# A change to a kernel

A Trainium2 kernel in Tile for eight cores. Each change is traced through the code before it is run; then its result is given, and at the end why.

## The inputs

From the reference program:

~~~python
D_MODEL = 1024
BATCH = 1
SEQ = 2048
DEPTH = 1
GRID_W = 64
CTX_LEN = 256
EPS = 1e-6
HGRN_HEADS = 4
HGRN_DK = 128
HGRN_DV = 128
HGRN_W = HGRN_HEADS * HGRN_DK
HGRN_VW = HGRN_HEADS * HGRN_DV
HGRN_CHUNK = 64
SGU_HEADS = 4
SGU_HEAD_DIM = 128
SGU_W = SGU_HEADS * SGU_HEAD_DIM
SGU_CHUNK = 128
ROWS_PER_CHUNK = SGU_CHUNK // GRID_W
MIX_W = HGRN_VW + SGU_W
IN_W = 3 * HGRN_W + 2 * HGRN_VW + 2 * SGU_W
SPLIT_POINTS = (HGRN_W, 2 * HGRN_W, 3 * HGRN_W, 3 * HGRN_W + HGRN_VW,
                3 * HGRN_W + 2 * HGRN_VW, 3 * HGRN_W + 2 * HGRN_VW + SGU_W)
N_GROUPS = 4
EXPERTS_PER_GROUP = 8
N_EXPERTS = N_GROUPS * EXPERTS_PER_GROUP
TOP_K = 2
D_EXPERT = 512
MOE_BLOCK = 128
kernel_name = 'hybrid_hgrn2_sgu_hmoe_dit'
_first_inputs = setup_float32
_narrow_inputs = setup_float32
~~~

The reference program's inputs, by name, type and shape, before any split over the cores:

~~~text
x: bfloat16 [1, 2048, 1024]
c: bfloat16 [1, 1024]
ctx: bfloat16 [1, 256, 1024]
c_ctx: bfloat16 [1024]
norm1: bfloat16 [1, 1024]
norm2: bfloat16 [1, 1024]
w_mod: bfloat16 [1, 1024, 6144]
b_mod: bfloat16 [1, 6144]
w_in: bfloat16 [1, 1024, 3584]
lb_logits: bfloat16 [1, 2, 512]
hgrn_norm: bfloat16 [1, 512]
sgu_norm: bfloat16 [1, 512]
sgu_w: bfloat16 [1, 4, 128, 128]
sgu_b: bfloat16 [1, 4, 128]
w_out: bfloat16 [1, 1024, 1024]
w_group: bfloat16 [1, 1024, 4]
b_group: bfloat16 [1, 4]
w_router: bfloat16 [1, 1024, 32]
b_router: bfloat16 [1, 32]
w_gate: bfloat16 [1, 32, 1024, 512]
w_up: bfloat16 [1, 32, 1024, 512]
w_down: bfloat16 [1, 32, 512, 1024]
final_norm: bfloat16 [1024]
~~~

## The kernel

This version passes the check below. Parts that the changes do not touch are left out, as marked.

~~~python
import numpy as np
import ml_dtypes
import concourse.bass as bass
import concourse.tile as tile
from concourse import mybir
from concourse.libnrt import PhysicalAddress, get_dma_mask_from_physical, logical_to_physical_core_id
from concourse.kernels.custom_comms.mesh import tile_mesh_allgather_device, tile_mesh_alltoall_device
BF = mybir.dt.bfloat16
F32 = mybir.dt.float32
I32 = mybir.dt.int32
U32 = mybir.dt.uint32
U16 = mybir.dt.uint16
ALU = mybir.AluOpType
ACT = mybir.ActivationFunctionType
RG = [list(range(8))]
EPS = 1e-6
CAP = 384
NB = CAP // 128
PAIR = 64
HALF = CAP // 2
LIMIT_E, LIMIT_H, LIMIT_P = CAP, HALF, PAIR
NL = 13
BLOCKS = [[(3 * e + b, 128 * b, 128) for b in range(3)] for e in range(3)] + \
    [[(9, 0, 128), (10, 128, 64), (11, HALF, 128), (12, HALF + 128, 64)]]
N_EXP = 32
ROUND128 = 1.5 * 2.0 ** 30
from concourse.dve_ops import TENSOR_MUL_SAT
ALL = ("core_a", "core_b", "hbm")
def input_shard_spec():
    return {
        "x": (None, ALL, None),
        "w_gate": (None, None, None, None),
    }
def _consts():
# ... lines 35 to 38 left out
    A = ((ch_t == ch_i) & (t <= i)).astype(np.float32) - ((ch_t == ch_i) & (t % 64 <= 31)).astype(np.float32)
    lim = np.where(ch_i < 3, 64 * (ch_i + 1) + 31, 255)
    KT = ((t > i) & (t <= lim)).astype(np.float32)
    r = [64 * m + 31 for m in range(4)]
    G = np.stack([(np.arange(n) <= r[m]) for m in range(4)], 1).astype(np.float32)
    tt = np.arange(n)
    D = np.stack([(tt > r[0]) & (tt <= r[1]), (tt > r[1]) & (tt <= r[2]), (tt > r[2]) & (tt <= r[3]),
# ... lines 46 to 53 left out
    def add(name, a):
        nonlocal off
        a = np.asarray(a, np.float32)
        assert a.shape[0] == 128
        cols[name] = (off, a.shape[1])
        off += a.shape[1]
        parts.append(a)
# ... lines 61 to 94 left out
def kernel(tc, ins, outs):
# ... lines 96 to 104 left out
    V, S, G_, T = nc.vector, nc.scalar, nc.gpsimd, nc.tensor
    H = nc.dram_tensor("h2_all", [2048, 1024], BF)
    with tc.sbuf_pool(name="base", bufs=1) as base, tc.psum_pool(name="psum", bufs=8) as psp, \
            tc.sbuf_pool(name="wts", bufs=12) as wp:
        def ps(dt=F32):
            return psp.tile([128, 512 if dt == F32 else 1024], dt, name="bank", tag="bank")
        def chunk(k):
            return wp.tile([128, k, 4096 // k], BF, name="wchunk", tag="wchunk")
        cb = base.tile([128, cnp.shape[1]], BF, name="cb")
        def C(name, lo=0, n=None):
            o, w = cols[name]
            return cb[:, o + lo:o + (w if n is None else lo + n)]
        tc.keep_in_program_order(S.preload_act_table_set("exp_and_others"))
        SY = mybir.DependencyInfo(mybir.DependencyClass.Sync, mybir.DependencyReason.DATA)
        chain = []
        def ld(out, in_, w=3, after=None):
            d = nc.sync.dma_start(out=out, in_=in_)
            if len(chain) >= w:
                tc.add_manual_dep(d.ins, chain[-w].ins.name, SY, reason="pace")
            if after is not None:
                tc.add_manual_dep(d.ins, after.ins.name, SY, reason="after")
            chain.append(d)
            return d
        x_sb = base.tile([128, 2, 1024], BF, name="x_sb")
        zt = base.tile([128, 256], BF, name="zt")
        G_.memset(zt[:], 0.0)
        pg = base.tile([128, 4], BF, name="pg")
        epst = base.tile([128, 1], F32, name="epst")
        V.memset(epst[:], EPS)
        malls = {nm: base.tile([128, 8, 2 * nj], F32, name="mall" + nm) for nm, nj in (("a", 2), ("b", 4))}
        rcv = base.tile([128, 8, 2, 66], BF, name="rcv")
        rcv2 = base.tile([128, 2, 8, 64], BF, name="rcv2")
        idr = base.tile([128, 8, 8], BF, name="idr")
        bvec = base.tile([128, 5, 8], BF, name="bvec")
        from contextlib import ExitStack
        late_stack = ExitStack()
        with tc.sbuf_pool(name="pa", bufs=1) as pa:
            zs = ExitStack()
            pz = zs.enter_context(tc.sbuf_pool(name="pz", bufs=1))
            rows = pa.tile([128, 128], BF, name="rows")
            rowc = pa.tile([16, 128], BF, name="rowc")
            ctx_sb = pz.tile([128, 2, 1024], BF, name="ctx_sb")
            wma = wp.tile([128, 8, 256], BF, name="wma", tag="wchunk")
            wcx = pz.tile([128, 8, 320], BF, name="wcx")
# ... lines 149 to 162 left out
            ET = mybir.EngineType
# ... lines 164 to 168 left out
            def xch(i, out_, in_, **kw):
                n = cc.remote_dma_broadcast_einops(out_, in_, remote_sem=cc.sems[i], **kw)
                cc.wait_inc(cc.sems[i], n, acquire=[out_])
# ... lines 172 to 174 left out
            def idle0(n):
                for _ in range(n):
                    T.matmul(w0[:, 0:128], C("I"), C("I"), start=True, stop=True)
            idle0(13)
            sg = pa.tile([128, 16], F32, name="sg")
            S.activation(sg[:], rC[:, 0:16], ACT.Tanh, scale=0.5)
            sil = pa.tile([128, 2, 8], BF, name="sil")
            silt = pa.tile([128, 16], F32, name="silt")
# ... lines 183 to 185 left out
            mod = pa.tile([128, 2, 48], F32, name="mod")
            def modsend(nm, w, nj):
                mps = ps()
                for j in range(nj):
                    for k in range(8):
                        T.matmul(mps[:, 2 * j:2 * j + 2], w[:, k, j * 128:(j + 1) * 128], sil[:, :, k],
                                 start=(k == 0), stop=(k == 7))
                mloc = pa.tile([128, 2 * nj], F32, name="mloc" + nm)
                V.tensor_copy(mloc[:], mps[:, 0:2 * nj])
                xch("ab".index(nm), malls[nm][:], mloc[:], repeat="R p f -> S p R f")
            def modrecv(nm, nj, b0):
                for a in range(2):
                    V.tensor_tensor(mod[:, a, b0:b0 + 8 * nj].rearrange("p (r j) -> p r j", r=8),
                                    malls[nm][:].rearrange("p r (j a) -> p a r j", a=2)[:, a],
                                    vec[:, 48 + b0:48 + b0 + 8 * nj].rearrange("p (r j) -> p r j", r=8), ALU.add)
# ... lines 201 to 205 left out
            vec = pa.tile([128, 96], F32, name="vec")
            V.tensor_copy(vec[:], rT[:, 0:96])
            h1T = pa.tile([128, 8, 256], BF, name="h1T")
            hcT = pz.tile([128, 8, 256], BF, name="hcT")
            A1 = pa.tile([128, 2, 8], F32, name="A1")
            hh = nc.sync.snap(pid // 2)
            eh = nc.sync.snap(pid % 2)
            W = {}
            def ldw(nm, src, w=3):
                W[nm] = chunk(8)
                for k in range(0, 8, 4):
                    ld(W[nm][:, k:k + 4], src[:, k:k + 4], w=w)
# ... lines 218 to 225 left out
            wsg = pa.tile([128, 4, 128], BF, name="wsg")
            bsg = pa.tile([128, 4, 128], BF, name="bsg")
            wr = base.tile([128, 8, 36], BF, name="wr")
            brow = base.tile([1, 36], BF, name="brow")
# ... lines 230 to 236 left out
            ]
            def ldw_small(nm, src):
                W[nm] = chunk(8)
                for k in range(0, 8, 4):
                    ld(W[nm][:, k:k + 4], src[:, k:k + 4])
                    if small:
                        ld(*small.pop(0), w=4)
# ... lines 244 to 250 left out
            def rms(src, ncol, tag):
                ssq = pa.tile([128, 1], F32, name="ssq" + tag)
                junk = pa.tile([128, 1024], BF, name="junk", tag="junk", bufs=1)
                S.activation(junk[:, 0:ncol], src, ACT.Square, scale=ncol ** -0.5, accum_out=ssq[:])
                r = pa.tile([128, 1], F32, name="rst" + tag)
                S.activation(r[:], ssq[:], ACT.Ln, bias=epst[:])
                S.activation(r[:], r[:], ACT.Exp, scale=-0.5)
                return r
            def norm1a(nm, src):
                xn = pz.tile([128, 2, 1024], BF, name="xn", tag="xn", bufs=1)
                for t in range(2):
                    r = rms(src[:, t], 1024, f"n1{nm}{t}")
                    V.tensor_scalar(xn[:, t], src[:, t], r[:], None, ALU.mult)
                return xn
            def norm1t(xn, fill=0):
                tps = [ps(BF) for k2 in range(2)]
                for t in range(2):
                    for k in range(8):
                        o = k % 4 * 256 + t * 128
                        T.transpose(tps[k // 4][:, o:o + 128], xn[:, t, k * 128:(k + 1) * 128], C("I"))
                    if t == 0:
                        idle0(fill)
                return tps
            def norm1b(tps, dst, a):
                for kk in range(4):
                    for k2 in range(2):
                        k = k2 * 4 + kk
                        tp = tps[k2]
                        if k2 == 0:
                            V.tensor_scalar(dst[:, k], tp[:, kk * 256:(kk + 1) * 256], A1[:, a, k:k + 1],
                                            mod[:, a, k:k + 1], ALU.mult, ALU.add)
                        else:
                            S.activation(dst[:, k], tp[:, kk * 256:(kk + 1) * 256], ACT.Identity,
                                         scale=A1[:, a, k:k + 1], bias=mod[:, a, k:k + 1])
# ... lines 285 to 289 left out
            def log_gates(zps, lf, lk, n):
                ab = pz.tile([128, 512], F32, name="ab", tag="ab", bufs=2)
                S.activation(ab[:, 0:n], zps, ACT.Abs)
                S.activation(ab[:, 0:n], ab[:, 0:n], ACT.Exp, scale=-1.0)
                S.activation(ab[:, 0:n], ab[:, 0:n], ACT.Ln, bias=1.0)
                V.scalar_tensor_tensor(lf, zps, 0.0, ab[:, 0:n], ALU.min, ALU.subtract)
                V.tensor_tensor(lk, lf, zps, ALU.subtract)
            lf = pz.tile([128, 2, 2, 512], BF, name="lf")
            lk = pz.tile([128, 2, 2, 512], BF, name="lk")
            def zmm(d, t):
                z = ps()
                for k in range(8):
                    T.matmul(z[:], h1T[:, k, t * 128:(t + 1) * 128], W["zf" if d == 0 else "zb"][:, k],
                             start=(k == 0), stop=(k == 7))
                return z
# ... lines 305 to 312 left out
            vt = pa.tile([128, 2, 512], BF, name="vt")
            vz = pz.tile([128, 2, 4, 2, 128], BF, name="vz")
            G_.memset(vz[:].rearrange("p a b c d -> p (a b c d)"), 0.0)
            for t in range(2):
                z = ps()
                for k in range(8):
                    T.matmul(z[:], h1T[:, k, t * 128:(t + 1) * 128], W["i"][:, k], start=(k == 0), stop=(k == 7))
                S.copy(vt[:, t], z[:])
                for hf in range(2):
                    sl = slice(hf * 64, hf * 64 + 64)
                    V.tensor_copy(vz[sl, t, :, hf, :], vt[sl, t].rearrange("p (h e) -> p h e", h=4))
            lfc = pz.tile([128, 2, 256], BF, name="lfc")
            lkc = pz.tile([128, 2, 256], BF, name="lkc")
            ic = pz.tile([128, 2, 64], BF, name="ic")
# ... lines 327 to 335 left out
            sgq = pa.tile([128, 2], F32, name="sgq")
            def vmm(t):
                z = ps()
                for k in range(8):
                    T.matmul(z[:], h1T[:, k, t * 128:(t + 1) * 128], W["v"][:, k], start=(k == 0), stop=(k == 7))
                V.tensor_copy(vraw[:, t], z[:])
            gp = ps()
            first = True
            for d in range(2):
                for h in range(4):
                    for t in range(2):
                        T.matmul(gp[:, (d * 4 + h) * 8:(d * 4 + h + 1) * 8], lf[:, d, t, h * 128:(h + 1) * 128],
                                 C(f"C{d}{t}"), start=first, stop=(d == 1 and h == 3 and t == 1), skip_group_check=True)
                        first = False
            gx = pa.tile([128, 2, 4, 8], F32, name="gx")
            S.activation(gx[:].rearrange("p a b c -> p (a b c)"), gp[:, 0:64], ACT.Exp)
            kt = pz.tile([128, 2, 2, 512], BF, name="kt")
            for d in range(2):
                for t in range(2):
                    kp = ps()
                    srcs = [t] if (t == 1) == (d == 0) else [0, 1]
                    for n, a in enumerate(srcs):
                        T.matmul(kp[:], C(f"KT{d}{a}{t}"), lf[:, d, a], start=(n == 0), stop=False)
# ... lines 359 to 361 left out
            ktc = pz.tile([128, 2, 256], BF, name="ktc")
            for t in range(2):
                kp = ps()
                for d in range(2):
                    cs = slice(d * 128, d * 128 + 128)
                    ot = kp[:, cs]
                    T.matmul(ot, C("GT" if d == 0 else "LT"), lfc[:, t, cs], start=(d == 0), stop=False, skip_group_check=True)
                    if (d == 0 and t == 0) or (d == 1 and t == 1):
                        T.matmul(ot, C("ONE"), lfc[:, 1 - t, cs], start=False, stop=False, skip_group_check=True)
                    T.matmul(ot, C("I"), lkc[:, t, cs], start=False, stop=(d == 1), skip_group_check=True)
# ... lines 372 to 378 left out
            st = pz.tile([128, 2, 8, 64], F32, name="st")
# ... lines 380 to 382 left out
            spt = pa.tile([128, 2, 4, 3, 128], BF, name="spt")
            snd = pz.tile([128, 8, 2, 66], BF, name="snd")
            for d in range(2):
                for h in range(4):
                    up = ps()
                    for t in range(2):
                        T.matmul(up[:, t * 256:(t + 1) * 256], kt[:, d, t, h * 128:(h + 1) * 128],
                                 vz[:, t, h].rearrange("p a b -> p (a b)"), start=True, stop=True)
                    ph = (lambda n: n) if d == 0 else (lambda n: 3 - n)
                    pool = (d, h) in ((0, 1), (1, 0))
                    if pool:
                        us = pz.tile([128, 512], F32, name="ab", tag="ab", bufs=2)
                        S.copy(us[:], up[:])
                        up = us
                    u = lambda n: up[:, ph(n) * 128:(ph(n) + 1) * 128]
                    so = snd[:, 2 * h:2 * h + 2, d, 0:64]
                    sv = spt[:, d, h]
                    if pool:
                        G_.tensor_copy(sv[:, 0], u(0))
                        two = lambda a: a.rearrange("p (a b) -> p a b", a=2)
                        for n in (1, 2, 3):
                            o_ = two(sv[:, n]) if n < 3 else so
                            G_.tensor_tensor(o_, two(sv[:, n - 1]), gx[:, d, h, 3 + n:4 + n].unsqueeze(2).to_broadcast([128, 2, 64]),
                                             ALU.mult)
                            G_.tensor_tensor(o_, o_, two(u(n)), ALU.add)
                        continue
                    S.copy(sv[:, 0], u(0))
                    for n in (1, 2):
                        V.scalar_tensor_tensor(sv[:, n], sv[:, n - 1], gx[:, d, h, 3 + n:4 + n], u(n), ALU.mult, ALU.add)
# ... lines 412 to 420 left out
            for e2 in range(2):
                V.tensor_copy(snd[:].rearrange("p (h e) d f -> p e d h f", e=2)[:, e2, :, :, 64:66].bitcast(F32)[:, :, :, 0],
                              gx[:, :, :, 7])
            fl = lambda a: a.rearrange("p r d f -> p r (d f)")
            xch(2, fl(rcv[:]), fl(snd[:]), rearrange="R P S F -> S P R F")
            bg = pa.tile([128, 1024], BF, name="bg")
            b1 = pa.tile([128, 1024], BF, name="b1")
            b2 = pa.tile([128, 1024], BF, name="b2")
            def brow_(v, dst, copy=None):
                for n in range(2):
                    bp = ps()
                    for kk in range(4):
                        T.matmul(bp[:, kk * 128:(kk + 1) * 128],
                                 bvec[:, v, n * 4 + kk:n * 4 + kk + 1].to_broadcast([128, 128]), C("I"), start=True, stop=True)
                    (copy or S.copy)(dst[:, n * 512:(n + 1) * 512], bp[:])
            qT = pa.tile([128, 4, 256], BF, name="qT")
            E = pa.tile([128, 2, 4, 2, 2, 128], BF, name="E")
            qd = pa.tile([128, 2, 4, 256], BF, name="qd")
            qc = pa.tile([128, 2, 4, 256], BF, name="qc")
            def factors(d):
                for h in range(4):
                    ep = ps()
                    hs = slice(h * 128, h * 128 + 128)
                    for t in range(2):
                        T.matmul(ep[:, t * 256:(t + 1) * 256], lf[:, d, t, hs], C(f"AA{d}"), start=(t == 0), stop=False,
                                 skip_group_check=True)
                        T.matmul(ep[:, t * 256 + 128:(t + 1) * 256], lk[:, d, t, hs], C("I"), start=False, stop=(t == 1),
                                 skip_group_check=True)
                    S.activation(E[:, d, h].rearrange("p a b c -> p (a b c)"), ep[:], ACT.Exp)
            factors(0)
            for h2_ in range(2):
# ... lines 452 to 458 left out
                if h2_ == 0:
                    brow_(0, bg)
            def scale_wo(eng, n, kk):
                eng.tensor_tensor(wo[n][:, kk:kk + 2], wo[n][:, kk:kk + 2],
                                  bg[:, n * 512:(n + 1) * 512].unsqueeze(1).to_broadcast([128, 2, 512]), ALU.mult)
            for kk in (4, 6):
# ... lines 465 to 473 left out
            for sp_ in sps:
                S.copy(sp_[:].rearrange("p (a b) -> p a b", a=2), zt[:].unsqueeze(1).to_broadcast([128, 2, 256]))
            ups = []
            for h2_ in range(2):
# ... lines 478 to 484 left out
            for t in range(2):
                S.activation(gv[:, t], vraw[:, t], ACT.Gelu_apprx_tanh)
                jq = pa.tile([128, 1024], BF, name="junk", tag="junk", bufs=1)
                S.activation(jq[:, 0:512], gv[:, t], ACT.Square, scale=512 ** -0.5, accum_out=sgq[:, t:t + 1])
            for h2_ in range(2):
                S.activation(gu[:, h2_ * 2:h2_ * 2 + 2].rearrange("p a b -> p (a b)"), ups[h2_][:], ACT.Gelu_apprx_tanh)
            dcy = lambda r, d: rcv[:, r, d, 64:66].bitcast(F32)
            for r in range(7):
                V.scalar_tensor_tensor(st[:, 0, r + 1], st[:, 0, r], dcy(r, 0), rcv[:, r, 0, 0:64], ALU.mult, ALU.add)
                q = 7 - r
                V.scalar_tensor_tensor(st[:, 1, q - 1], st[:, 1, q], dcy(q, 1), rcv[:, q, 1, 0:64], ALU.mult, ALU.add)
            snd2 = pz.tile([128, 8, 2, 64], BF, name="snd2")
            V.tensor_copy(snd2[:].rearrange("p r d e -> p d r e"), st[:])
            xch(3, rcv2[:], snd2[:], rearrange="R P S d e -> S P d R e")
            sc = pa.tile([128, 2, 2, 4, 128], BF, name="sc")
            for d in range(2):
                for t in range(2):
                    sp_ = sps[2 * d + t]
                    for h in range(4):
                        for a in range(4):
                            hi = (a % 2 == 1) == (d == 0)
                            c0 = (a // 2) * 64 + (a % 2) * 32 if hi else (a // 2) * 64
                            n = 32 if hi else 64
                            T.matmul(sp_[32 * a:32 * a + 32, h * 128 + c0:h * 128 + c0 + n],
                                     E[:, d, h, t, 1, 32 * a:32 * a + 32],
                                     qd[:, d, h, t * 128 + c0:t * 128 + c0 + n],
                                     start=False, stop=(h == 3 and a == 3), skip_group_check=True,
                                     tile_position=(0, 32 * a))
                    V.tensor_tensor(sc[:, d, t], sp_[:].rearrange("p (a b) -> p a b", a=4),
# ... lines 514 to 519 left out
            WE = []
            def load_expert(e, after=None, later=0):
# ... lines 522 to 526 left out
                for t_, nm in ((g_, "w_gate"), (u_, "w_up"), (d_, "w_down")):
                    kk = t_.shape[1]
                    src = ins[nm][0, bass.ds(ex, 1)].rearrange("e (k p) f -> p e k f", p=128)
                    for hf in range(2):
                        sl = slice(hf * kk // 2, (hf + 1) * kk // 2)
                        if e < 2 or t_ is d_:
                            todo.append((t_[:, sl].unsqueeze(1), src[:, :, sl]))
                        else:
                            fs = slice(hf * 256, hf * 256 + 256)
                            todo.append((t_[:, :, fs].unsqueeze(1), src[:, :, :, fs]))
                if e >= 2:
                    todo[1], todo[2] = todo[2], todo[1]
                for i, a in enumerate(todo[:6 - later]):
                    ld(*a, w=3 if e < 2 and i + e > 1 else 2, after=after)
                WE.append((g_, u_, d_))
                return todo[6 - later:]
# ... lines 543 to 549 left out
            x2 = pr.tile([128, 2, 1024], BF, name="x2")
            bc = pr.tile([128, 2, 1024], BF, name="bc")
            h2 = pr.tile([128, 2, 1024], BF, name="h2")
            h2T = pr.tile([128, 2, 8, 128], BF, name="h2T")
            wst = pl.tile([128, 4, 128], BF, name="wst")
            tp = ps(BF)
            for h in range(4):
                T.transpose(tp[:, h * 128:(h + 1) * 128], wsg[:, h], C("I"))
            V.tensor_copy(wst[:].rearrange("p a b -> p (a b)"), tp[:, 0:512])
            sgl = pa.tile([128, 4, 256], BF, name="sgl")
            hgain = pa.tile([128, 4], F32, name="hgain")
# ... lines 561 to 564 left out
            for nm in ("g",):
                for h2_ in range(2):
# ... lines 567 to 572 left out
                    if True:
                        th = pl.tile([128, 512], BF, name="th", tag="th", bufs=2)
                        S.activation(th[:], qp[:], ACT.Tanh, scale=0.5)
                        tg = pl.tile([128, 512], BF, name="tg", tag="tg", bufs=2)
                        V.scalar_tensor_tensor(tg[:], th[:], 1.0, qp[:], ALU.add, ALU.mult)
                        for hh_ in range(2):
                            h = h2_ * 2 + hh_
                            V.tensor_scalar(sgl[:, h], tg[:, hh_ * 256:(hh_ + 1) * 256], hgain[:, h:h + 1], None, ALU.mult)
            tc.keep_in_program_order(S.preload_act_table_set("natural_log_exp_and_others"))
            mixT = pl.tile([128, 8, 256], BF, name="mixT")
            S.activation(sgq[:], sgq[:], ACT.Ln, bias=epst[:])
# ... lines 584 to 589 left out
            for h in range(4):
# ... lines 591 to 597 left out
                for n in range(1, 4):
                    for d in range(2):
                        c_ = n if d == 0 else 3 - n
                        mm.append((op[:, c_ * 64:(c_ + 1) * 64], spt[:, d, h, n - 1], qd[:, d, h, c_ * 64:(c_ + 1) * 64]))
                for d in range(2):
# ... lines 603 to 605 left out
                o2 = pl.tile([128, 256], BF, name="o2", tag="o2", bufs=4)
# ... lines 607 to 612 left out
            lnv = pl.tile([128, 4, 256], F32, name="lno")
            rro = pl.tile([128, 4, 256], BF, name="rro")
# ... lines 615 to 618 left out
            for t in range(2):
                for h in range(4):
                    mx = pl.tile([128, 128], BF, name="mx", tag="mx", bufs=4)
# ... lines 622 to 624 left out
            for h in range(4):
                t1 = pl.tile([128, 256], BF, name="t1o", tag="t1o", bufs=2)
# ... lines 627 to 640 left out
            rn = [pl.tile([128, 1], F32, name=f"rn2{t}") for t in range(2)]
            sq2 = [pl.tile([128, 2], F32, name=f"sq2{t}") for t in range(2)]
            hms = [[pl.tile([128, 512], F32, name=f"hm{t}{n}") for n in range(2)] for t in range(2)]
            def norm2_sq(t, n):
                jq = pa.tile([128, 1024], BF, name="junk", tag="junk", bufs=1)
                S.activation(jq[:, 0:512], xos[t][n][:], ACT.Square, scale=1 / 32, accum_out=sq2[t][:, n:n + 1])
                V.tensor_tensor(hms[t][n][:], xos[t][n][:], b1[:, n * 512:(n + 1) * 512], ALU.mult)
                if n == 0:
                    V.tensor_scalar(rn[t][:], sq2[t][:, 0:1], EPS, None, ALU.add)
            def norm2_r(t):
                S.activation(rn[t][:], sq2[t][:, 1:2], ACT.Ln, bias=rn[t][:])
                S.activation(rn[t][:], rn[t][:], ACT.Exp, scale=-0.5)
            def norm2_h(t, n):
                ns = slice(n * 512, n * 512 + 512)
                V.scalar_tensor_tensor(h2[:, t, ns], hms[t][n][:], rn[t][:], b2[:, ns], ALU.mult, ALU.add)
# ... lines 656 to 666 left out
        def gather_h(t):
            return cc.remote_dma_broadcast_einops(H[t * 1024:(t + 1) * 1024, :], h2[:, t], remote_sem=cc.sems[5],
                                                  repeat="R p f -> S (R p) f")
        hinc = gather_h(0)
        with tc.sbuf_pool(name="pb", bufs=1, reuse_waits="tile") as pb:
            iox = pb.tile([128, 128, 8], BF, name="iox")
            hix = pb.tile([128, NL, 16], BF, name="hix")
# ... lines 674 to 676 left out
            fld = pb.tile([128, 3, 16], BF, name="fld")
# ... lines 678 to 680 left out
            idl = pb.tile([128, 2, 2, 2], BF, name="idl")
            wgt = pb.tile([128, 2, 2], F32, name="wgt")
            one1 = C("ONE")[0:1, :]
            lps = []
            for t in range(2):
                tp = ps(BF)
                for k in range(8):
                    T.transpose(tp[:, k * 128:(k + 1) * 128], h2[:, t, k * 128:(k + 1) * 128], C("I"))
                (V.tensor_copy if t else S.copy)(h2T[:, t].rearrange("p a b -> p (a b)"), tp[:])
                lp = ps()
                for k in range(8):
# ... lines 692 to 694 left out
            for t in range(2):
                for n in range(2):
                    S.copy(x2[:, t, n * 512:(n + 1) * 512], xos[t][n][:])
            s_ = lambda shape, dt, nm: [pb.tile(shape, dt, name=f"{nm}{t}") for t in range(2)]
            lg, gm, em = s_([128, 8], F32, "lg"), s_([128, 8], F32, "gm"), s_([128, 8], F32, "em")
# ... lines 700 to 705 left out
            steps = [
                lambda t: V.tensor_copy(lg[t][:, 0:4], lps[t][:, 0:4]),
                lambda t: V.max(gm[t][:], lg[t][:]),
                lambda t: V.max_index(gi[t][:], gm[t][:], lg[t][:]),
                lambda t: V.tensor_copy(gif[t][:], gi[t][:, 0:1]),
                lambda t: V.tensor_scalar(neg[t][:], C("GID"), gif[t][:], -1e30, ALU.not_equal, ALU.mult),
                lambda t: V.tensor_tensor(le[t][:], neg[t][:], lps[t][:, 4:36], ALU.add),
                lambda t: V.max(em[t][:], le[t][:]),
                lambda t: V.max_index(ei[t][:], em[t][:], le[t][:]),
                lambda t: V.tensor_copy(idl[:, 0, t], ei[t][:, 0:2]),
                lambda t: V.scalar_tensor_tensor(idl[:, 1, t], gif[t][:].to_broadcast([128, 2]), -8.0, ei[t][:, 0:2],
                                                 ALU.mult, ALU.add),
            ]
# ... lines 719 to 723 left out
            steps2 = [
                lambda t: V.tensor_scalar(d4[t][:], lg[t][:, 0:4], gm[t][:, 0:1], None, ALU.subtract),
                lambda t: S.activation(e4[t][:], d4[t][:], ACT.Exp, accum_out=den[t][:]),
                lambda t: V.tensor_tensor(dd[t][:], em[t][:, 1:2], em[t][:, 0:1], ALU.subtract),
                lambda t: S.activation(ed[t][:], dd[t][:], ACT.Exp),
                lambda t: V.tensor_scalar(dn2[t][:], ed[t][:], 1.0, den[t][:], ALU.add, ALU.mult),
                lambda t: V.reciprocal(wgt[:, t, 0:1], dn2[t][:]),
                lambda t: V.tensor_tensor(wgt[:, t, 1:2], wgt[:, t, 0:1], ed[t][:], ALU.mult),
            ]
            xch(4, idr[:], idl[:].rearrange("p k t j -> p (k t j)"), repeat="R p f -> S p R f")
# ... lines 734 to 743 left out
            PT = pb.tile([128, 2, 4, 128], BF, name="PT")
            wc = pb.tile([128, 2, 8], F32, name="wc")
            mo = pb.tile([128, 2, 8], BF, name="mo")
            oj = pb.tile([128, 2, 2, 8], F32, name="oj")
            idlf = pb.tile([128, 2, 2], F32, name="idlf")
            tc.keep_in_program_order(S.preload_act_table_set("silu_and_others"))
            rk, rb = ps(), ps()
            T.matmul(rk[:, 0:64], C("I"), C("GOFF"), start=True, stop=False, skip_group_check=True)
            T.matmul(rk[:, 0:64], C("I"), C("FLR"), start=False, stop=False, skip_group_check=True)
            T.matmul(rb[:, 0:16], C("I"), C("ONE", 0, 16), start=True, stop=False, skip_group_check=True)
            eq = pb.tile([128, 4, 8, 2, 2], BF, name="eq")
# ... lines 755 to 757 left out
            Mg = pb.tile([128, 4, 16], BF, name="Mg")
# ... lines 759 to 761 left out
            cM = pb.tile([128, 64], BF, name="cM")
            V.tensor_tensor_scan(cM[:], C("RST"), mflat, 0.0, ALU.mult, ALU.add)
            lim = pb.tile([128, 64], F32, name="lim")
# ... lines 765 to 772 left out
            po = pb.tile([128, 64], F32, name="po")
            mv = pb.tile([128, 64], F32, name="mv")
            V.tensor_tensor(mv[:], rk[:, 0:64], lim[:], ALU.is_lt)
            V.tensor_tensor(po[:], rk[:, 0:64], mv[:], ALU.mult)
            pos = pb.tile([128, 16], F32, name="pos")
            V.tensor_reduce(pos[:], po[:].rearrange("p (g r) -> p r g", g=4), mybir.AxisListType.X, ALU.add)
            lob = pb.tile([128, 2, 16], BF, name="lob")
            V.tensor_scalar(lob[:, 1], pos[:], ROUND128, ROUND128, ALU.add, ALU.subtract)
            V.tensor_copy(fld[:, 2], rb[:, 0:16])
            V.tensor_tensor(lob[:, 0], pos[:], lob[:, 1], ALU.subtract)
            oh = pb.tile([128, NL, 16], BF, name="oh")
            V.tensor_tensor(oh[:], hix[:],
                            lob[:, 1].unsqueeze(1).to_broadcast([128, NL, 16]), ALU.is_equal)
            ohh = pb.tile([128, 3, NL, 16], BF, name="ohh")
            V.tensor_tensor(ohh[:], oh[:].unsqueeze(1).to_broadcast([128, 3, NL, 16]),
                            fld[:].unsqueeze(2).to_broadcast([128, 3, NL, 16]), ALU.mult)
            ohl = pb.tile([128, 2, 128, 8], BF, name="ohl")
            for r0, r1 in ((0, 8), (8, 16)):
                n = r1 - r0
                V.tensor_tensor(ohl[:, r0 // 8, :, r0 % 8:r0 % 8 + n], iox[:, :, 0:n],
                                  lob[:, 0, r0:r1].unsqueeze(1).to_broadcast([128, 128, n]), ALU.is_equal)
            c5 = rk[:, 64:69]
            wid = pb.tile([128, 14], I32, name="wid")
            V.memset(wid[:, 13:], 1)
            V.tensor_scalar(wid[:, 0:3], c5[:, 0:3], 1.0, float(CAP), ALU.max, ALU.min)
            V.tensor_scalar(wid[:, 3:5], c5[:, 3:5], 1.0, float(HALF), ALU.max, ALU.min)
            wf = pb.tile([128, 8], F32, name="wf")
            V.tensor_scalar(wf[:, 0:5], c5, 128.0, 511.0, ALU.is_gt, ALU.mult)
            V.tensor_scalar(wf[:, 5:8], c5[:, 0:3], 256.0, 511.0, ALU.is_gt, ALU.mult)
            V.tensor_scalar(wid[:, 5:13], wf[:], 1.0, None, ALU.add)
            lst = ps()
            nl = 3 * NL
            for r in range(16):
                T.matmul(lst[:, 0:nl], ohl[:, r // 8, :, r % 8], ohh[:, :, :, r].rearrange("p a b -> p (a b)"), start=(r == 0), stop=(r == 15))
            wq = ps()
            for _ in range(9):
                T.matmul(wq[:], C("I"), cb[:, 0:512], start=True, stop=True)
            idx = pb.tile([128, 2, NL], U32, name="idx")
            lsb = pb.tile([128, 3, NL], F32, name="lsb")
            V.tensor_copy(lsb[:].rearrange("p a b -> p (a b)"), lst[:, 0:nl])
            V.scalar_tensor_tensor(idx[:, 0], lsb[:, 0], 128.0, lsb[:, 1], ALU.mult, ALU.add)
            tk = pb.tile([128, 3, NL], F32, name="tk")
            V.tensor_scalar(tk[:, 1], lsb[:, 2], 0.0, 65536.0, ALU.is_equal, ALU.mult)
            V.scalar_tensor_tensor(tk[:, 2], lsb[:, 0], float(PAIR), lsb[:, 2], ALU.mult, ALU.add)
            V.tensor_tensor(tk[:, 2], tk[:, 2], tk[:, 1], ALU.add)
            V.tensor_scalar(tk[:, 1], lsb[:, 2], float(PAIR + 1), 65536.0, ALU.is_ge, ALU.mult)
            V.scalar_tensor_tensor(idx[:, 1], tk[:, 2], 1.0, tk[:, 1], ALU.subtract, ALU.add)
            for st_ in steps2[4:]:
                for t in range(2):
                    st_(t)
            V.tensor_copy(idlf[:], idl[:, 1])
            for t in range(2):
                for j in range(2):
                    V.tensor_scalar(oj[:, j, t], C("IOTA", 0, 8), idlf[:, t, j:j + 1], None, ALU.is_equal)
                V.tensor_scalar(wc[:, t], oj[:, 0, t], wgt[:, t, 0:1], None, ALU.mult)
                V.scalar_tensor_tensor(wc[:, t], oj[:, 1, t], wgt[:, t, 1:2], wc[:, t], ALU.mult, ALU.add)
            V.tensor_tensor(mo[:], oj[:, 0], oj[:, 1], ALU.add)
            regs = {}
            for eng, et in ((T, mybir.EngineType.PE), (S, mybir.EngineType.Activation), (V, mybir.EngineType.DVE)):
                _, wv = nc.values_load_multi_w_load_instructions(
                    wid[0:1, :], engines=[et], min_val=1, max_val=512,
                    skip_runtime_bounds_check_because="clamped where they are computed")
                regs[eng] = [eng.shape_register(i) for i in range(13)]
                one = wv[13]
                if eng is T:
                    one_pe = one
                for i in range(13):
                    tc.keep_in_program_order(eng.move_shape([regs[eng][i]], [[(1, wv[i]), (one, one), (one, one), (one, one)]]))
            ms.close()
            def dyn(ap, eng, i):
                return ap.shape_from_register(regs[eng][i])
            def mul(o_, a_, b_):
                V.custom_op(TENSOR_MUL_SAT, out=o_, in0=a_, in1=b_, s0=3e38, s1=-3e38)
            es = ExitStack()
            pe = es.enter_context(tc.sbuf_pool(name="pe", bufs=1))
            xg = pe.tile([128, NL, 1024], BF, name="xg")
            for bl in BLOCKS:
                for b, _, n in bl:
                    gth = G_.indirect_dma_start(out=xg[0:n, b], out_offset=None, in_=H[:, :],
                                                in_offset=bass.IndirectOffsetOnAxis(ap=idx[0:n, 0, b:b + 1], axis=0))
                if bl is BLOCKS[0]:
                    for a in held[1:]:
                        ld(*a, w=2, after=gth)
            load_expert(3, after=gth)
            Oh = pe.tile([128, 2, 4, 8, 16], BF, name="Oh")
            def combine_weights(part):
                for t, c in [(t, c) for t in range(2) for c in range(8)][part * 4:part * 4 + 4]:
                    V.tensor_scalar(Oh[:, t, :, c], C("IOTA", 0, PAIR).rearrange("p (a b) -> p a b", a=4),
                                    rps[:, t * 8 + c:t * 8 + c + 1], wc[:, t, c:c + 1], ALU.is_equal, ALU.mult)
            def combine_weights_t():
                tp = ps(BF)
                for t in range(2):
                    for a in range(4):
                        T.transpose(tp[:, (t * 4 + a) * 128:(t * 4 + a + 1) * 128], Oh[:, t, a].rearrange("p c b -> p (c b)"), C("I"))
                S.copy(PT[:].rearrange("p t a b -> p (t a b)"), tp[:])
            yrg = pe.tile([128, 6, 1024], BF, name="yrg")
            slr = pe.tile([128, 2, CAP], BF, name="slr")
            actp = pe.tile([128, 2, 4, 512], BF, name="actp")
            G_.memset(yrg[:].rearrange("p a b -> p (a b)"), 0.0)
            G_.memset(actp[:].rearrange("p a b c -> p (a b c)"), 0.0)
            xTs = {}
            def load_x(e):
                xT = pe.tile([128, 8, CAP], BF, name="xT", tag="xT", bufs=2)
                for i, (b, off, n) in enumerate(BLOCKS[e]):
                    tp = ps(BF)
                    for k in range(8):
                        T.transpose(tp[:, k * n:(k + 1) * n], xg[0:n, b, k * 128:(k + 1) * 128], C("I")[0:n, 0:n])
                    src = tp[:, 0:8 * n].rearrange("p (k s) -> p k s", k=8)
                    dst = xT[:, :, off:off + n]
                    (V.tensor_copy if i % 2 == (e > 0) else S.copy)(dst, src)
                xTs[e] = xT
            flag = pb.tile([1, 1], I32, name="flag")
            idle = pb.tile([1, 1], I32, name="idle")
            o32 = pe.tile([128, 32, 8, 2, 2], BF, name="o32")
            a32 = pe.tile([128, 512], BF, name="a32")
            def over_count(part):
                if part < 2:
                    V.tensor_tensor(o32[:, :, :, part], idv[:, 0, part].unsqueeze(1).to_broadcast([128, 32, 8, 2]),
                                    C("IOTA", 0, 32).unsqueeze(2).unsqueeze(3).to_broadcast([128, 32, 8, 2]), ALU.is_equal)
                else:
                    with nc.allow_low_precision("counts up to 2 are exact"):
                        V.tensor_reduce(a32[:], o32[:].rearrange("p e r t j -> p (e r t) j"), mybir.AxisListType.X, ALU.add)
            def over_flag():
                np_ = ps()
                T.matmul(np_[0:1, :], C("ONE", 0, 1), a32[:], start=True, stop=True)
                cnt = pe.tile([1, 32], F32, name="cnt")
                pair = pe.tile([1, 8, 16], F32, name="pair")
# ... lines 900 to 904 left out
                half = pe.tile([1, 8, 2], F32, name="half")
                V.tensor_reduce(half[:], np_[0:1, 384:512].rearrange("p (c r t) -> p c t r", c=8, r=8),
                                mybir.AxisListType.X, ALU.add)
                mx2 = pe.tile([1, 3], F32, name="mx2")
                V.tensor_reduce(mx2[:, 2:3], half[:].rearrange("p a b -> p (a b)"), mybir.AxisListType.X, ALU.max)
                V.tensor_scalar(mx2[:, 2:3], mx2[:, 2:3], float(LIMIT_H - LIMIT_P), None, ALU.subtract)
                yield
                V.tensor_reduce(mx2[:, 0:1], cnt[:], mybir.AxisListType.X, ALU.max)
                V.tensor_reduce(mx2[:, 1:2], pair[:].rearrange("p a b -> p (a b)"), mybir.AxisListType.X, ALU.max)
                V.tensor_scalar(mx2[:, 0:1], mx2[:, 0:1], float(LIMIT_E - LIMIT_P), None, ALU.subtract)
                yield
                V.tensor_tensor(mx2[:, 0:1], mx2[:, 0:1], mx2[:, 1:2], ALU.max)
                V.tensor_tensor(mx2[:, 0:1], mx2[:, 0:1], mx2[:, 2:3], ALU.max)
                V.tensor_scalar(flag[:], mx2[:, 0:1], float(LIMIT_P), None, ALU.is_gt)
                yield
                wk = pe.tile([1, 2, 32], F32, name="wk")
                for q in range(2):
                    V.tensor_scalar(wk[:, q], cnt[:], 128.0 * (q + 1), 2.1, ALU.is_gt, ALU.mult)
                V.tensor_tensor(wk[:, 1], wk[:, 0], wk[:, 1], ALU.add)
                V.tensor_scalar(wk[:, 0], cnt[:], 48.0, 0.0364, ALU.max, ALU.mult)
                V.tensor_tensor(wk[:, 0], wk[:, 0], wk[:, 1], ALU.add)
                yield
                w8 = pe.tile([1, 3, 8], F32, name="w8")
                V.tensor_reduce(w8[:, 0], wk[:, 0, 0:24].rearrange("p (g c) -> p c g", g=3), mybir.AxisListType.X, ALU.add)
                V.scalar_tensor_tensor(w8[:, 0], w8[:, 0], 12.4, wk[:, 0, 24:32], ALU.max, ALU.add)
                own = pe.tile([1, 4], F32, name="own")
                V.tensor_copy(own[:, 0:1], pg[0:1, 0:1])
                V.tensor_scalar(w8[:, 1], cb[0:1, cols["IOTA"][0]:cols["IOTA"][0] + 8], own[:, 0:1], None, ALU.is_equal)
                yield
                V.tensor_tensor(w8[:, 1], w8[:, 1], w8[:, 0], ALU.mult)
                V.tensor_reduce(own[:, 1:2], w8[:, 1], mybir.AxisListType.X, ALU.add)
                V.tensor_reduce(own[:, 2:3], w8[:, 0], mybir.AxisListType.X, ALU.max)
                yield
                V.tensor_tensor(own[:, 3:4], own[:, 2:3], own[:, 1:2], ALU.subtract)
                V.tensor_scalar(own[:, 3:4], own[:, 3:4], 44.0, -245.0, ALU.mult, ALU.add)
                V.tensor_scalar(idle[:], own[:, 3:4], 96.0, 512.0, ALU.max, ALU.min)
            em_ = tc.manual_schedule(engines={ET.PE, ET.Activation, ET.DVE, ET.Pool})
            em_.__enter__()
            load_x(0)
            rp = ps()
            T.matmul(rp[:, 0:16], C("LT"), mo[:].rearrange("p t c -> p (t c)"), start=True, stop=True)
            rps = pb.tile([128, 16], F32, name="rps")
            V.tensor_copy(rps[:], rp[:, 0:16])
            def gate_up(e, f, v, off=0, n=CAP):
                wg_, wu_, _ = WE[e]
                cs = slice(off, off + n)
                gp_, up_ = ps(), ps()
                for o_, w_ in ((gp_, wg_), (up_, wu_)):
                    for k in range(8):
                        T.matmul(dyn(o_[:, 0:n], T, v), w_[:, k, f * 128:(f + 1) * 128],
                                 dyn(xTs[e][:, k, cs], T, v), start=(k == 0), stop=(k == 7))
                S.activation(dyn(slr[:, f % 2, 0:n], S, v), dyn(gp_[:, 0:n], S, v), ACT.Silu)
                ao = 256 if off else 0
                mul(dyn(actp[:, e % 2, f, ao:ao + n], V, v), dyn(up_[:, 0:n], V, v), dyn(slr[:, f % 2, 0:n], V, v))
            nys = [0]
            scat = []
            def down(e, blocks):
                for (b, off, n), reg in blocks:
                    off += 64 if off >= HALF and e == 3 else 0
                    y = yrg[:, nys[0] % 6]
                    nys[0] += 1
                    dy = (lambda ap, eng: dyn(ap, eng, reg)) if reg is not None else (lambda ap, eng: ap)
                    for c in range(2):
                        yp = ps()
# ... lines 969 to 972 left out
                        mul(dy(y[:, cs], V), dy(yp[:], V), dy(bc[:, 0, cs], V))
                    sd = G_.indirect_dma_start(out=H[:, :], out_offset=bass.IndirectOffsetOnAxis(ap=idx[0:n, 1, b:b + 1], axis=0),
                                               in_=y[0:n], in_offset=None, bounds_check=1023, oob_is_err=False)
                    tc.declare_no_dep(sd.ins, group="scatter", reason="scattered rows are distinct")
# ... lines 977 to 981 left out
            def send_half(t):
                for n in range(2):
                    q = 2 * t + n
                    xin = H[t * 512:(t + 1) * 512, n * 512:(n + 1) * 512].rearrange("(s a p) f -> p s a f", p=16, a=4)
                    inc = cc.remote_dma_broadcast_einops(yr[t][:, n * 4:n * 4 + 4], xin, remote_sem=cc.sems[q],
                                                         rearrange="R p S a f -> S (R p) a f")
                    sent.append(cc.last_trigger)
                    cc.wait_inc(cc.sems[q], inc, acquire=[yr[t][:, n * 4:n * 4 + 4]])
            flow = over_flag()
            for e in range(3):
                for f in range(4):
                    gate_up(e, f, e)
                    if e == 0 and f < 3:
                        over_count(f)
                    if e:
                        next(flow, None)
                load_x(e + 1)
                down(e, [(bl, None if i == 0 else 5 * i + e) for i, bl in enumerate(BLOCKS[e])])
            yr = [chunk(8) for t in range(2)]
            ev = [chunk(8) for q in range(4)]
# ... lines 1002 to 1018 left out
            idle_reg = T.shape_register(13)
            tc.keep_in_program_order(T.move_shape([idle_reg], [[(1, iv[0]), (one_pe, one_pe), (one_pe, one_pe), (one_pe, one_pe)]]))
            down(3, [(BLOCKS[3][2], None), (BLOCKS[3][3], 9)])
            em_.__exit__(None, None, None)
# ... lines 1023 to 1025 left out
            with tc.If(fv != 0):
                with tc.sbuf_pool(name="fb", bufs=1) as fb:
                    wx = fb.tile([128, 2, 32], F32, name="wx")
                    idf = fb.tile([128, 2, 2], F32, name="idf")
                    V.tensor_copy(idf[:], idl[:, 0])
                    wj = fb.tile([128, 32], F32, name="wj")
# ... lines 1032 to 1037 left out
                    wcol = fb.tile([128, 2], F32, name="wcol")
                    fact = fb.tile([128, 4, 256], BF, name="fact")
                    fsl = fb.tile([128, 256], BF, name="fsl")
                    fy = fb.tile([128, 512], BF, name="fy")
                    fw_ = fb.tile([128, 512], F32, name="fw_")
                    fu = fb.tile([128, 256], F32, name="fu")
                    with tc.For_i(0, N_EXP) as i:
# ... lines 1045 to 1048 left out
                        for f in range(4):
# ... lines 1050 to 1055 left out
                            S.activation(fsl[:], gp_[:, 0:256], ACT.Silu)
                            S.copy(fu[:], up_[:, 0:256])
                            V.tensor_tensor(fact[:, f], fsl[:], fu[:], ALU.mult)
                        xps = [ps() for _ in range(4)]
                        for t in range(2):
                            for n in range(2):
# ... lines 1062 to 1069 left out
                                T.matmul(xp[:], C("I"), fy[:], start=False, stop=True)
                                S.copy(x2[:, t, ns], xp[:])
            pc = es.enter_context(tc.sbuf_pool(name="pc", bufs=1, reuse_waits="tile"))
            send_half(1)
            fin = pc.tile([128, 2, 1024], BF, name="fin")
# ... lines 1075 to 1077 left out
            tc.add_manual_dep(pre.ins, warm.ins.name, SY, reason="table")
            def idle_(n):
                for i in range(n):
                    T.matmul(wm_[:].shape_from_register(idle_reg), C("I"), bc[:, 0, 0:512].shape_from_register(idle_reg),
                             start=True, stop=True)
            fm = tc.manual_schedule(engines={ET.PE, ET.Activation, ET.DVE})
            fm.__enter__()
            for t in range(2):
                idle_(32 if t else 2)
                ssq = pb.tile([128, 2], F32, name=f"fs{t}")
                jk = pc.tile([128, 512], BF, name="jk", tag="jk", bufs=1)
                sc = pc.tile([128, 1024], BF, name="sc", tag="sc", bufs=1)
                rr = pb.tile([128, 1], F32, name=f"fr{t}")
# ... lines 1091 to 1107 left out
            if True:
                for arm in tc.SwitchCoreId([mybir.EngineType.Pool, mybir.EngineType.SP], n=128):
                    rank = arm.logical % 8
                    dst = logical_to_physical_core_id(arm.logical - rank, arm.node_id_4)
                    pa_ = PhysicalAddress.from_phys(dst, node_id=arm.node_id_4)
                    mask = get_dma_mask_from_physical(int(arm) % 128, dst)
                    if rank:
                        for q, (t, n) in enumerate(pieces):
                            cc.remote_dma(ev[q][:, rank], fin[:, t, n * 512:(n + 1) * 512], remote_sem=cc.sems[4 + q],
                                          pid=pa_.pnc, routing_id=pa_.rid, dma_engine_mask=mask)
                    else:
                        inc = 0
                        for r in range(1, 8):
                            src = logical_to_physical_core_id(arm.logical + r, arm.node_id_4)
                            inc += bin(get_dma_mask_from_physical(src, dst)).count("1")
                        for q, (t, n) in enumerate(pieces):
                            if n == 0:
# ... lines 1125 to 1131 left out
~~~

## The check

Each version is built for the chip and then run in the instruction-level simulator with its race detector on. The run must end, and the outputs must be finite and agree with the reference within bounds. A version can fail by a data race, a semaphore race, a deadlock, NaN or inf, wrong values, a read of memory that it has not written, or a refusal by the build. The simulator fills memory that was never written with NaN and refuses most reads of bytes that still belong to an earlier tile. Tile gives a tile its slot at its first write; tiles of one tag take their slots in the order in which the code first writes them, while other ready work may be reordered; a deadlock over slots is found when the kernel is built. The race detector takes semaphore waits and drains, with what follows from them, as order. Queue order serves between TensorE's matmuls and transposes, except in the row-tile case below; on another engine it does not order a compute instruction's write after an earlier compute instruction's read, whatever the distance. It also counts as data races, when nothing orders them, two engines on one PSUM bank and 32-partition quadrant, reads included; two matmuls from different row tiles of one tiling mode into one bank and quadrant; and two Pool instructions in which different Q7 cores both read or both write the same 16 partitions, the cores being counted from each operand's start partition. A wait on an engine's compute instruction covers its earlier compute instructions. Most reads of SBUF or PSUM bytes last written under another tensor's name are refused, padding included.

## Change 1, to the kernel above

~~~diff
--- before.py
+++ after.py
@@ -792,14 +792,15 @@
                 V.tensor_tensor(ohl[:, r0 // 8, :, r0 % 8:r0 % 8 + n], iox[:, :, 0:n],
                                   lob[:, 0, r0:r1].unsqueeze(1).to_broadcast([128, 128, n]), ALU.is_equal)
             c5 = rk[:, 64:69]
-            wid = pb.tile([128, 14], I32, name="wid")
-            V.memset(wid[:, 13:], 1)
+            wid = pb.tile([128, 16], I32, name="wid")
+            V.memset(wid[:, 13:14], 1)
             V.tensor_scalar(wid[:, 0:3], c5[:, 0:3], 1.0, float(CAP), ALU.max, ALU.min)
             V.tensor_scalar(wid[:, 3:5], c5[:, 3:5], 1.0, float(HALF), ALU.max, ALU.min)
             wf = pb.tile([128, 8], F32, name="wf")
             V.tensor_scalar(wf[:, 0:5], c5, 128.0, 511.0, ALU.is_gt, ALU.mult)
             V.tensor_scalar(wf[:, 5:8], c5[:, 0:3], 256.0, 511.0, ALU.is_gt, ALU.mult)
             V.tensor_scalar(wid[:, 5:13], wf[:], 1.0, None, ALU.add)
+            V.tensor_scalar(wid[:, 14:16], wid[:, 6:8], 128.0, None, ALU.min)
             lst = ps()
             nl = 3 * NL
             for r in range(16):
@@ -836,6 +837,7 @@
                 one = wv[13]
                 if eng is T:
                     one_pe = one
+                    wt_pe = {1: wv[14], 2: wv[15]}
                 for i in range(13):
                     tc.keep_in_program_order(eng.move_shape([regs[eng][i]], [[(1, wv[i]), (one, one), (one, one), (one, one)]]))
             ms.close()
@@ -873,10 +875,15 @@
             xTs = {}
             def load_x(e):
                 xT = pe.tile([128, 8, CAP], BF, name="xT", tag="xT", bufs=2)
+                if e in wt_pe:
+                    tc.keep_in_program_order(T.move_shape([regs[T][0]], [[(1, wt_pe[e]), (one_pe, one_pe), (one_pe, one_pe),
+                                                                         (one_pe, one_pe)]]))
+                dt_ = lambda ap, b: dyn(ap, T, 0) if e in wt_pe and b else ap
                 for i, (b, off, n) in enumerate(BLOCKS[e]):
                     tp = ps(BF)
                     for k in range(8):
-                        T.transpose(tp[:, k * n:(k + 1) * n], xg[0:n, b, k * 128:(k + 1) * 128], C("I")[0:n, 0:n])
+                        T.matmul(dt_(tp[:, k * n:(k + 1) * n], i), xg[0:n, b, k * 128:(k + 1) * 128], dt_(C("I")[0:n, 0:n], i),
+                                 start=True, stop=True, is_transpose=True)
                     src = tp[:, 0:8 * n].rearrange("p (k s) -> p k s", k=8)
                     dst = xT[:, :, off:off + n]
                     (V.tensor_copy if i % 2 == (e > 0) else S.copy)(dst, src)
@@ -926,7 +933,7 @@
                 yield
                 w8 = pe.tile([1, 3, 8], F32, name="w8")
                 V.tensor_reduce(w8[:, 0], wk[:, 0, 0:24].rearrange("p (g c) -> p c g", g=3), mybir.AxisListType.X, ALU.add)
-                V.scalar_tensor_tensor(w8[:, 0], w8[:, 0], 12.4, wk[:, 0, 24:32], ALU.max, ALU.add)
+                V.scalar_tensor_tensor(w8[:, 0], w8[:, 0], 11.0, wk[:, 0, 24:32], ALU.max, ALU.add)
                 own = pe.tile([1, 4], F32, name="own")
                 V.tensor_copy(own[:, 0:1], pg[0:1, 0:1])
                 V.tensor_scalar(w8[:, 1], cb[0:1, cols["IOTA"][0]:cols["IOTA"][0] + 8], own[:, 0:1], None, ALU.is_equal)
~~~

### Trace

1. The hunks, in order.
 - `wid` grows from 14 to 16 int32 columns. The memset narrows to column 13. A new VectorE op writes columns 14:16 from columns 6:8, capped at 128.
 - `wt_pe = {1: wv[14], 2: wv[15]}` is kept for the TensorE load only.
 - `load_x` moves a new width into shape register `regs[T][0]` for e = 1 and 2. For blocks i = 1 and 2 it runs the transposes, now `T.matmul(..., is_transpose=True)`, with output and moving operand under that register. The copies out of the `bank` tile `tp` are unchanged.
 - In `over_flag`, 12.4 becomes 11.0.

2. `wid`. Columns 0:3 and 3:5 come from the clamps, 5:13 from `wf` plus 1, 13 from the memset, and 14:16 from the new line. All 16 are written before the `values_load_multi_w_load_instructions` that reads `wid[0:1, :]`. With `wid[:, 13:]` left as it was, the memset would have covered 14:16 too; it was narrowed, so each column has one writer. The new op reads columns 6:8, which the line directly before it wrote on the same engine. The Trainium skill's page "VectorE: DVE Perf Modes" says that the pipeline drain does not make such a read safe without a semaphore, but the accesses are to a tile that Tile tracks, and it places the wait. Size per partition goes from 56 to 64 bytes, which is negligible. Input and output are int32 in SBUF and 128.0 is an immediate: legal, and exact in fp32.

3. What the values are. `V.tensor_scalar(wf[:, 0:5], c5, 128.0, 511.0, ALU.is_gt, ALU.mult)` gives 511 or 0, so `wid[:, 5:10]` is 512 or 1 for slots 0 to 4. Columns 6 and 7 therefore speak for expert slots 1 and 2. Capped, `wid[14]` is 128 if slot 1 has more than 128 rows and 1 otherwise; `wid[15]` is the same for slot 2. The index matches the dictionary keys. Two more values are loaded on each of three engines; whether scalar registers run short there does not show on these lines.

4. Reuse of `regs[T][0]`. Question: does any later TensorE instruction still need the count of expert 0 in it? On TensorE, register 0 is used by `gate_up(0, f, 0)`, f = 0..3, and all four are written before `load_x(1)`. `down(0, ...)` uses `None`, 5 and 10. `gate_up(1, f, 1)` and `gate_up(2, f, 2)` use registers 1 and 2, and `down` uses 6, 11, 7 and 12. The rewrite for e = 2 follows the transposes of e = 1 under `keep_in_program_order` and the manual PE schedule. Lines 1002 to 1018, with expert 3's gate and up, are left out; nothing printed uses register 0 there. ScalarE and VectorE have their own register 0, which is not moved. No fault shows.

5. The transpose itself. `T.matmul(out, xg[0:n, b, 128 columns], C("I")[0:n, 0:n])` keeps `xg` stationary and the identity moving, so out = in.T @ I. Cutting the moving operand to one column and the output to one column keeps the shapes equal and yields row 0 of the block. For width 1 the output is an odd count of bf16. The Trainium skill's PSUM page states that an odd count zeroes the half-word after the last element. So each k writes columns 128k and 128k+1 at the most. For e = 0 and 3 `dt_` returns the plain AP, as it does for i = 0.

6. Run `load_x(1)` on a core whose slot 1 has at most 128 rows, so the width is 1.
 - `BLOCKS[1]` is (3,0,128), (4,128,128), (5,256,128).
 - i = 0: static, k = 0..7 writes columns 0..1023 of a bf16 bank, all 2 KiB. The copy reads 8·128 = 1024 columns. Complete.
 - i = 1: a fresh `tp = ps(BF)`. k = 0 writes column 0 (with the zeroed neighbour 1), k = 1 column 128, ..., k = 7 column 896. At most 16 of 1024 columns are written in each partition.
 - Then `src = tp[:, 0:8 * n].rearrange(...)` with n = 128, and the copy (i % 2 = 1 equals e > 0, so `V.tensor_copy`) reads all 1024 columns. Neither `src` nor `dst` goes through `dyn`.
 - i = 2: another fresh tile, filled as sparsely, read whole by `S.copy`.

7. Question: does anything fill the remaining 1008 columns under this tile's name? `ps` only calls `psp.tile`; there is no memset of `tp`, and the new matmuls are its only writers. The tag `bank` has eight slots, and by then they have carried many tiles: `gp_`, `up_`, earlier `tp`s, `rp`. The unwritten columns hold an earlier tile's bytes. By contrast, `gate_up` writes and reads its banks under the same register, and `yrg` and `actp`, which are read wider than they may be written, get an explicit `G_.memset`. The bank has no such memset. The read is therefore of bytes last written under another tensor's name.

8. Question: would the values matter otherwise? `gate_up(1, f, 1)` reads `xT` only up to `wid[1]`, at most 128 columns, so the stale columns of blocks 1 and 2 would be ignored arithmetically. That makes wrong values an unlikely outcome, but the copy still reads the bytes, and the check refuses a read like that whatever is later done with the data.

9. Question: does the short width really occur? There are 2048 tokens with TOP_K = 2 over 32 experts, which is 4096 rows and a mean of 128 per expert. Slots 1 and 2 on eight cores make 16 chances for a count of 128 or less. All 16 being above the mean is very unlikely with inputs of this kind. On a core with more than 128, width 128 writes every column and nothing goes wrong.

10. The constant 11.0 only feeds `w8`, then `own` and `idle`, which is clamped to 96..512. It sets the width of idle matmuls whose results reach no output in the printed lines. Harmless to the check.

11. Ordering in the new code. The copies wait on the eight transposes by way of Tile's dependences on `tp`, and each tile is a bank of its own, so no race or bank conflict appears. The `move_shape` is a TensorE instruction reading already loaded values, so no wait cycle appears.

12. Weighing. Register contents, widths and order hold. The one fault is in steps 6 and 7: a full-bank copy of a tile that the narrowed transposes fill in at most 16 of 1024 columns. It is met at the first `load_x(1)` or `load_x(2)` on a core with a count of 128 or less, on every schedule. The forecast is a refused read of another tile's data in PSUM. The remaining doubt is whether the simulator counts a register-shaped write at its full static extent.

Verdict before the run: it reads memory that it has not written, or goes out of bounds (chance of passing: 10 in 100).

### Result

The version read memory that it had not written, or went out of bounds.

~~~text
concourse.bass_interp.WorkerFailure: Worker process crashed during simulation: 1 (exit code 1), 2 (exit code 1), 3 (exit code 1), 4 (exit code 1), 5 (exit code 1), 6 (exit code 1), 7 (exit code 1), 8 (exit code 1)
Worker 1 raised RuntimeError: Attempt to read data for psum tensor bank_1921 (id: 96) accessed memory that's potentially conflicting with
- bank_1286 (line 110, id: 73)
- bank_1825 (line 110, id: 88)
~~~

## Trying a fix

Steps 6 and 7 found it. `bank_1921` is most likely the sparsely filled `tp` of `load_x`; `bank_1286` and `bank_1825`, both made on line 110, are earlier tenants of its bank. Each narrowed tile needs its whole bank written under its own name before the transposes.

~~~diff
--- before.py
+++ after.py
@@ -882,4 +882,6 @@
                 for i, (b, off, n) in enumerate(BLOCKS[e]):
                     tp = ps(BF)
+                    if e in wt_pe and i:
+                        V.memset(tp[:].bitcast(F32), 0.0)
                     for k in range(8):
                         T.matmul(dt_(tp[:, k * n:(k + 1) * n], i), xg[0:n, b, k * 128:(k + 1) * 128], dt_(C("I")[0:n, 0:n], i),
~~~

Four zero fills cover all 1024 columns of the narrowed tiles as 512 fp32 words, a legal PSUM write, and the transposes overwrite their own columns. Tile orders fill, transposes and copy. The fills wait only for slots of tiles earlier in program order, so no deadlock is expected, and no space is added. The zeros lie beyond the columns that `gate_up` reads. Remaining risks are a refusal of the bitcast PSUM fill and a fault after this point that the crash hid. Chance of passing: 83 in 100.

The patched version passed the check.

The run confirms that the fill lets the narrowed tiles be read whole; the patched version was not run on a chip. The patch cures the read and keeps the narrowed transposes. It adds an order: the transposes of blocks 1 and 2 wait for a VectorE fill, at width 128 too, where they would write every column themselves. The cause's "needs its whole bank written" is too strong: a copy narrowed to the same width would do. No other printed place needs mending.

## Why change 1 failed

The rule comes from the check stated above: most reads of PSUM bytes last written under another tensor's name are refused, this copy's included, whatever is later done with the data. Before the change the same copy was safe because `T.transpose` filled all 1024 columns of `tp`.

On a chip (not run) only the checker would object, as far as the printed lines show: the stale columns reach `xT`, but `gate_up(1, f, 1)` and `gate_up(2, f, 2)` read at most 128 columns there, all from block 0.

The trace in hindsight. The forecast was right. Steps 6 and 7 decided it. The recount agrees: 8·128 = 1024 columns read, at most 8·2 = 16 written, so at least 1008 stale; registers 5, 10, 6, 11, 7 and 12 in `down`; 4096 rows over 32 experts, mean 128. Step 9 rested on likelihood for a count of 128 or less, and step 4 left open the hidden lines with expert 3's gate and up. The result settles the closing doubt: the register-shaped write was evidently not counted at its full static extent. It shows that Worker 1 met a short count, but not in which slot; the other seven workers also exited with code 1, and their texts are not printed. The patched version passed, so no second fault showed behind the first.

To carry over. When a shape register narrows the writes into a reused PSUM tile, check that every later read of that tile stays within what was written, for example by being narrowed by the same width on its own engine, or that the rest of what it reads is written first, even if the surplus values are never used.
